# A change to a kernel

A Trainium2 kernel in Tile. Each change is traced through the code before it is run; then its result is given, and at the end why.

## The inputs

From the reference program:

~~~python
D_MODEL = 1024
BATCH = 1
SEQ = 128
DEPTH = 1
DEC_BATCH = 1
DEC_SEQ = 2048
PAST_LEN = 128
GRID_W = 64
MIX_WIDTH = D_MODEL
A_WIDTH = MIX_WIDTH // 2
B_WIDTH = MIX_WIDTH - A_WIDTH
HEAD_DIM = 64
A_HEADS = A_WIDTH // HEAD_DIM
DECAY_LORA = 64
ICLR_LORA = 64
IN_WIDTH = 4 * A_WIDTH + 4 * B_WIDTH
IN_SPLITS = tuple(int(s) for s in np.cumsum([A_WIDTH] * 4 + [B_WIDTH] * 3))
NORM_EPS = 1e-6
GN_EPS = 64e-5
kernel_name = "bidir_rwkv7_shortconv_hybrid_dit_step"
_drawn_inputs = setup_inputs
def setup_inputs(seed: int = 0) -> dict:
    key = jax.random.key(seed)
    ks = jax.random.split(key, 32)
    f32 = jnp.float32
    L = DEPTH
    def nrm(k, shape, s):
        return jax.random.normal(k, shape, f32) * s
    return {
        "x_prompt": nrm(ks[0], (BATCH, SEQ, D_MODEL), 1.0),
        "x_sample": nrm(ks[1], (DEC_BATCH, DEC_SEQ, D_MODEL), 1.0),
        "c": nrm(ks[2], (DEC_BATCH, D_MODEL), 1.0),
        "state_wkv": nrm(ks[3], (DEC_BATCH, DEPTH, 2, A_HEADS, HEAD_DIM, HEAD_DIM), 0.5),
        "c_ctx": nrm(ks[4], (D_MODEL,), 1.0),
        "w_ada": nrm(ks[5], (L, D_MODEL, 3 * D_MODEL), 0.5 * D_MODEL ** -0.5),
        "b_ada": nrm(ks[6], (L, 3 * D_MODEL), 0.02),
        "norm_g": 1.0 + nrm(ks[7], (L, D_MODEL), 0.02),
        "w_in": nrm(ks[8], (L, D_MODEL, IN_WIDTH), D_MODEL ** -0.5),
        "shift_mu": jax.random.uniform(ks[9], (L, 3, A_WIDTH), f32),
        "decay_w0": jax.random.uniform(ks[10], (L, 2, A_WIDTH), f32, -4.0, 1.0),
        "decay_down": nrm(ks[11], (L, 2, D_MODEL, DECAY_LORA), D_MODEL ** -0.5),
        "decay_up": nrm(ks[12], (L, 2, DECAY_LORA, A_WIDTH), 0.5 * DECAY_LORA ** -0.5),
        "iclr_bias": nrm(ks[13], (L, 2, A_WIDTH), 0.5),
        "iclr_down": nrm(ks[14], (L, 2, D_MODEL, ICLR_LORA), D_MODEL ** -0.5),
        "iclr_up": nrm(ks[15], (L, 2, ICLR_LORA, A_WIDTH), 0.5 * ICLR_LORA ** -0.5),
        "kk_scale": 0.85 + nrm(ks[16], (L, A_WIDTH), 0.05),
        "ka_scale": 1.0 + nrm(ks[17], (L, A_WIDTH), 0.05),
        "bonus_rk": nrm(ks[18], (L, A_WIDTH), 0.1),
        "gn_w": 1.0 + nrm(ks[19], (L, A_WIDTH), 0.02),
        "gn_b": nrm(ks[20], (L, A_WIDTH), 0.02),
        "conv_w": nrm(ks[21], (L, 3, B_WIDTH), 3.0 ** -0.5),
        "w_out": nrm(ks[22], (L, MIX_WIDTH, D_MODEL), MIX_WIDTH ** -0.5),
        "final_g": 1.0 + nrm(ks[23], (D_MODEL,), 0.02),
    }
def setup_inputs(seed=0):
    import zlib
    import numpy as np
    out = dict(_drawn_inputs(seed))
    spreads = {}
    factors = {'state_wkv': 8.0, 'gn_w': 8.0, 'gn_b': 8.0, 'final_g': 2.904}
    for name, (base, spread) in spreads.items():
        noise = np.random.default_rng([zlib.crc32(name.encode()), seed]).standard_normal(out[name].shape)
        drawn = base * np.exp(spread * noise) if base else spread * noise
        out[name] = __import__('jax').numpy.asarray(drawn.astype(out[name].dtype))
    for name, factor in factors.items():
        out[name] = (out[name] * factor).astype(out[name].dtype)
    return out
~~~

## The kernel

This version passes the check below. Parts that the changes do not touch are left out, as marked.

~~~python
import numpy as np
from contextlib import ExitStack
import concourse.bass as bass
from concourse import mybir
from concourse.masks import make_identity
F32 = mybir.dt.float32
F32R = mybir.dt.float32r
BF16 = mybir.dt.bfloat16
AF = mybir.ActivationFunctionType
ALU = mybir.AluOpType
PSUM = bass.MemoryType.PSUM
DRAM = bass.MemoryType.DRAM
NT = 2176
NCTX = 128
BLK = [(0, 384), (384, 384), (768, 384), (1152, 384), (1536, 384), (1920, 256)]
THIRD = [(0, 1), (2, 3), (4, 5)]
DEC = 0.6065306597126334
V_MU, V_W0, V_IB, V_KK, V_KA, V_RK, V_GW, V_GB, V_CW, V_NG, V_BSH, V_BSC, V_C, V_CC = (
    0, 12, 20, 28, 32, 36, 40, 44, 48, 60, 68, 76, 84, 92)
NV = 100
D_MU1, D_MUH, D_W0H, D_IBH, D_KA2, D_RKQ, D_GWH, D_GBH, D_CWH = 0, 12, 24, 32, 40, 44, 48, 52, 56
ND = 68
OPS = dict(al0=0, rh0=1, ka0=2, be0=3, be1=0, ka1=1, rh1=2, al1=3)
class Ctx:
    pass
class Pool:
    def __init__(self, K, name, side, bufs=1, space=None):
        kw = dict(space=space) if space else {}
        self.cm = K.tc.tile_pool(name=name, bufs=bufs, side=side, reuse_waits="tile", **kw)
        self.tile = self.cm.__enter__().tile
    def close(self):
        self.cm.__exit__(None, None, None)
UNIT_FIRST = """
# ... lines 34 to 38 left out
UNIT = """
k v1+-1 vs+-2 lb+-2 mx+-1 rc+-1 s0+-1 v2+-1 w0 shv+-1 kA+-1 bb+-2 s1+-1 q0+-2 q1+-2 kk+-1 k1 a0 r1+-1 k2
pp+-1 r2+-1 ov+-1 c+-1 kn+-1 e1+-1 g+-1 ta0 shk gt+-1 kd+-1 ok shr+-1 v or+-1 e2+-1 ka+-1 b0+-1 sq b1+-1
sg+-1 al+-1 a1 hs hb+-1 t0 ls r tv+-1 rh+-1 ta1 w1 vm+-1 ss t1 tp
"""
def phase1(K):
    nc, tc, A, S = K.nc, K.tc, K.A, K.S
    V, G, P, T = nc.vector, nc.gpsimd, nc.scalar, nc.tensor
    cp = Pool(K, "p1c", "left")
    wp = Pool(K, "p1w", "left", 2)
    hl = Pool(K, "p1h", "left", 2)
    tp = Pool(K, "p1t", "left")
    ca = Pool(K, "p1ca", "right")
    hr = Pool(K, "p1hr", "right")
    ta_ = Pool(K, "p1ta", "right")
    pmm = Pool(K, "pmm", "left", 5, PSUM)
    pax = Pool(K, "pax", "right", 3, PSUM)
    idt = cp.tile([128, 128], F32, name="idt")
    make_identity(nc, idt)
    vec = cp.tile([128, NV], F32, name="vec")
    nc.sync.dma_start(vec[:], A["vec"])
    ones = tp.tile([128, 128], F32, tag="pv", name="ones", bufs=1)
    nc.sync.dma_start(ones[:], A["cst"][:, 0:128])
    onr = cp.tile([128, 128], F32R, name="onr")
    V.tensor_copy(onr[:], ones[:])
    onf = cp.tile([128, 128], F32R, name="onf")
    V.tensor_scalar(onf[:], ones[:], 0.0, 1.0, ALU.mult, ALU.add)
    smask = ca.tile([128, 384], F32, name="smask")
    eps = cp.tile([128, 1], F32, name="eps")
    V.memset(eps[:], 1e-6)
    nln2 = cp.tile([128, 1], F32, name="nln2")
    V.memset(nln2[:], -0.6931471805599453)
    one1 = cp.tile([128, 1], F32, name="one1")
    V.memset(one1[:], 1.0)
    dv = cp.tile([128, ND], F32, name="dv")
    def ts(o, i, s1, s2=None, o0=ALU.mult, o1=ALU.add, eng=V):
        if s2 is None:
            eng.tensor_scalar(o, i, s1, None, o0)
        else:
            eng.tensor_scalar(o, i, s1, s2, o0, o1)
# ... lines 79 to 86 left out
    def vcol(i):
        return vec[:, i:i + 1]
    def dcol(i):
        return dv[:, i:i + 1]
    def load_up():
        raw = ta_.tile([128, 2, 2, 512], F32, tag="x", name="upraw", bufs=1)
        for h in range(2):
            nc.sync.dma_start(raw[h * 64:h * 64 + 64], A["wup"].rearrange("n (d p) c -> p n d c", d=2))
        parts = ca.tile([128, 8, 512], F32R, tag="upx", name="ups")
        hi, lo = [parts[:, i:i + 4].rearrange("p (n d) c -> p n d c", d=2) for i in (0, 4)]
        for n in range(2):
            V.tensor_copy(hi[:, n], raw[:, n])
            V.tensor_tensor(lo[:, n], raw[:, n], hi[:, n].bitcast(F32), ALU.subtract)
            for d in range(2):
                up[n, d] = (hi[:, n, d], lo[:, n, d])
    kept = set()
    def load_w(cb):
        if cb in kept:
            w = wp.tile([128, 2, 8, 128], F32R, tag="w", name=f"w{cb}_{K.u()}", bufs=4)
            nc.sync.dma_start(w[:].bitcast(F32), S["wsp"][cb])
            return w
        raw = raw_w(cb)
        w = high_w(cb, raw)
        low_w(cb, raw, w, V)
        return w
    def raw_w(cb):
        raw = wp.tile([128, 8, 128], F32, tag="wr", name=f"wr{cb}_{K.u()}", bufs=2)
        nc.sync.dma_start(raw[:], A["win"][cb])
        return raw
    def high_w(cb, raw):
        w = wp.tile([128, 2, 8, 128], F32R, tag="w", name=f"w{cb}_{K.u()}", bufs=4)
        P.copy(w[:, 0], raw[:])
        return w
    def low_w(cb, raw, w, eng):
        eng.tensor_tensor(w[:, 1], raw[:], w[:, 0].bitcast(F32), ALU.subtract)
        nc.sync.dma_start(S["wsp"][cb], w[:].bitcast(F32))
        kept.add(cb)
    def make_h(j, x):
        t0, n = BLK[j]
        xt, rt = x
        hh = (hr if j in (0, 3) else hl).tile([128, 2, 8, 384], F32R, tag="h", name=f"h{j}")
        hs[j] = hh
        segs = [(0, 128, 1), (128, n, 0)] if j == 0 else [(0, n, 0)]
        for k in range(8):
            if k == 4:
                yield
            gs, sh = gsh[k // 4]
            for a, b, s in segs:
                c = slice(a, b)
                V.scalar_tensor_tensor(xt[:, k, c], xt[:, k, c], gs[:, k % 4, s:s + 1], rt[:, c], ALU.mult, ALU.mult)
                P.activation(hh[:, 0, k, c], xt[:, k, c], AF.Identity, bias=sh[:, k % 4, s:s + 1])
                V.scalar_tensor_tensor(hh[:, 1, k, c], xt[:, k, c], sh[:, k % 4, s:s + 1], hh[:, 0, k, c].bitcast(F32), ALU.add, ALU.subtract)
        yield
    def dense(w, hh, n, nm):
        ps = pmm.tile([128, 384], F32, tag="mm", name=f"mm{nm}_{K.u()}")
        products(ps, w, hh, n, range(8))
        return ps
    def products(ps, w, hh, n, ks):
        for k in ks:
            T.matmul(ps[:, :n], w[:, 0, k], hh[:, 0, k, :n], start=k == 0, stop=False)
            T.matmul(ps[:, :n], w[:, 0, k], hh[:, 1, k, :n], start=False, stop=False)
            T.matmul(ps[:, :n], w[:, 1, k], hh[:, 0, k, :n], start=False, stop=k == 7)
    sc = cp.tile([128, 8, 2], F32, name="silu_c")
    th = tp.tile([128, 8, 2], F32, tag="silth", name="silth")
    cin = vec[:, V_C:V_C + 16].rearrange("p (s k) -> p k s", s=2)
    P.activation(th[:], cin, AF.Tanh, scale=0.5)
    V.scalar_tensor_tensor(sc[:], th[:], 1.0, cin, ALU.add, ALU.mult)
    V.tensor_scalar(sc[:], sc[:], 0.5, None, ALU.mult)
    P.activation(th[:, 0, 0:1], eps[:], AF.Sqrt)
    def load_x(j, pool=ta_, tag="x"):
        t0, n = BLK[j]
        xt = pool.tile([128, 8, 384], F32, tag=tag, name=f"x{j}")
        nc.sync.dma_start(xt[:, :, :n], A["xt"].rearrange("(k p) t -> p k t", p=128)[:, :, t0:t0 + n])
        return xt
    scp = cp.tile([128, 8, 32], F32, name="scp")
    G.memset(scp[:], 0.0)
    V.tensor_copy(scp[:, :, 0:2], sc[:])
    sel = cp.tile([128, 2], F32, name="sel")
    nc.sync.dma_start(sel[:], A["cst"][:, 512:514])
    def mod_rows(ps, wt, ks):
        for i, k in enumerate(ks):
            q = 32 * (k % 4)
            T.matmul(ps[q:q + 32, :], scp[:, k, :], wt[:, i, :], start=k < 4, stop=k >= 4)
    def parts_of(t_, n, nm, eng):
        hi = ta_.tile([128, 384], F32R, tag="hsh", name=f"hsh{nm}", bufs=1)
        lo = ta_.tile([128, 384], F32R, tag="hsl", name=f"hsl{nm}", bufs=1)
        P.copy(hi[:, :n], t_[:, :n])
        eng.tensor_tensor(lo[:, :n], t_[:, :n], hi[:, :n].bitcast(F32), ALU.subtract)
        return hi, lo
    def part_sum(o, t_, n, nm, eng=G):
        hi, lo = parts_of(t_, n, nm, eng)
        ps = pax.tile([128, 384], F32, tag="ax", name=f"ps{nm}")
        T.matmul(ps[:, :n], o[:], hi[:, :n], start=True, stop=False)
        T.matmul(ps[:, :n], o[:], lo[:, :n], start=False, stop=True)
        return ps
    def norm(j, xt, eng=G):
        t0, n = BLK[j]
        acc = ta_.tile([128, 384], F32, tag="sq", name=f"ssq{j}", bufs=1)
        P.activation(acc[:, :n], xt[:, 0, :n], AF.Square)
        for k in range(1, 8):
            sq = ta_.tile([128, 384], F32, tag=("bs", "qq")[k % 2], name=f"sqx{j}_{k}", bufs=1)
            P.activation(sq[:, :n], xt[:, k, :n], AF.Square)
            V.tensor_tensor(acc[:, :n], acc[:, :n], sq[:, :n], ALU.add)
        ps = part_sum(onf, acc, n, f"q{j}", eng)
        rt = ta_.tile([128, 384], F32, tag="kk", name=f"rt{j}", bufs=1)
        P.activation(rt[:, :n], ps[:, :n], AF.Sqrt, bias=eps[:], scale=1.0 / 1024)
        for c in range(0, n, 128):
            V.reciprocal(rt[:, c:c + 128], rt[:, c:c + 128])
        return xt, rt
    hsl = [hr.tile([128, 8, 512], F32, tag="h", name="wadas0")]
    hsl += [hl.tile([128, 12, 512], F32, tag="h", name=f"wadas{i}") for i in range(1, 3)]
    gsh = []
    xb = {}
    hs = {}
    psf = []
    def first_products(ws, ks):
        n = BLK[0][1]
        if ks[0] == 0:
            psf.extend(pmm.tile([128, 384], F32, tag="mm", name=f"mmf{i}_{K.u()}") for i in range(len(ws)))
        for ps, w in zip(psf[-len(ws):], ws):
            products(ps, w, hs[0], n, ks)
    psm = {}
    for i, b in enumerate((0, 2, 1, 3)):
        pr = pmm.tile([128, 512], F32, tag="mm", name=f"psrow{b}")
        for k2 in range(2):
            wt = hsl[i][:, k2 * 4:k2 * 4 + 4] if i < 3 else hsl[k2 + 1][:, 8:12]
            nc.sync.dma_start(wt, A["wada"][b][:, k2 * 4:k2 * 4 + 4])
            mod_rows(pr, wt, range(k2 * 4, k2 * 4 + 4))
        if i == 0:
            x0 = load_x(0)
        if i == 1:
            wlora = [load_w(32), load_w(33)]
            x1 = load_x(1, ca, "upx")
        if i == 2:
            ws0 = [load_w(cb) for cb in (4, 0)]
        rows = tp.tile([128, 512], F32, tag="pv", name=f"modrow{b}", bufs=1)
        V.tensor_copy(rows[:], pr[:])
        hf = b % 2
        if hf not in psm:
            psm[hf] = pax.tile([128, 8, 2], F32, tag="ax", name=f"psmod{hf}")
        for cb in range(4):
            T.matmul(psm[hf][:, b // 2 * 4 + cb, :], rows[:, cb * 128:(cb + 1) * 128], sel[:], start=True, stop=True)
        if b >= 2:
            gs = cp.tile([128, 4, 2], F32, name=f"gs{hf}")
            sh = cp.tile([128, 4, 2], F32, name=f"sh{hf}")
# ... lines 232 to 234 left out
            V.scalar_tensor_tensor(gs[:], gs[:], 1.0, ad(V_NG), ALU.add, ALU.mult)
            gsh.append((gs, sh))
        if i == 0:
            xb[0] = norm(0, x0, V)
        if i == 1:
            h0 = make_h(0, xb[0])
            next(h0)
            xb[1] = norm(1, x1, V)
            first_products(wlora, range(4))
    next(h0)
    first_products(ws0, range(4))
    first_products(wlora + ws0, range(4, 8))
    NRAW = 3
    rawl = [cp.tile([128, 6, 66], F32, name=f"rawl{i}") for i in range(NRAW)]
    rawc = [cp.tile([128, 130], F32, name=f"rawc{i}") for i in range(1)]
# ... lines 250 to 255 left out
    pp = ca.tile([128, 912], F32, name="pp")
# ... lines 257 to 259 left out
    carry = cp.tile([128, 2, 3, 64], F32, name="vcarry")
    cnt = dict(raw=0, rawc=0)
    def rot(lst, key):
        i = cnt[key]
        cnt[key] = i + 1
        return lst[i % len(lst)]
    def lat_off(j):
        return 128 if j == 0 else 0
    def spill(name, g, j, t_, nm):
        t0, n = BLK[j]
        dst = S[f"ops{name[2]}"][OPS[name]] if name in OPS else S[name]
        nc.sync.dma_start(dst[g * 128:(g + 1) * 128, t0:t0 + n], t_[:, :n])
    MI = dict(k=1, r=0, v=2)
    HOME = dict(k=("q1", "sh", 2), r=("q1", "sh", 2), v=("ob", "bsv", 1))
# ... lines 274 to 276 left out
    def recurrence(t3, units, js, lws, pre, following):
        one = lambda u, tag, pool=ta_, b=1, dt=F32: pool.tile([128, 384], dt, tag=tag, name=f"{tag}_{u.g}_{u.j}_{K.u()}", bufs=b)
        two = lambda u, tag: ta_.tile([128, 2, 384], F32, tag=tag, name=f"{tag}_{u.g}_{u.j}_{K.u()}", bufs=1)
        xs = ta_.tile([128, 8, 384], F32, tag="x", name=f"xs{t3}")
        slot = dict(al=xs[:, 0:2], rh=xs[:, 2:4], ka=xs[:, 4:6], be=xs[:, 6:8])
        U = []
        for i, (g, j) in enumerate(units):
            u = Ctx()
            u.g, u.j, u.n, u.lo, u.last = g, j, BLK[j][1], lat_off(j), j == js[-1]
            u.nch = u.n // 64
            u.ps, u.sh, u.q1, u.o, u.rp = {}, {}, {}, {}, {}
            if i == 0 and pre:
                u.ps.update(k=pre[0], r=pre[1])
            U.append(u)
        raws = {}
        asked, split = [], []
        def ask():
            while asked and (len(raws) < 2):
                x, cb = asked.pop(0)
                raws[x] = cb, raw_w(cb)
        def project(x, i):
            if i == len(units):
                following[x] = dense(wts[x], hs[js[0]], BLK[js[0]][1], "cugb"["krvg".index(x)])
                return
            u = U[i]
            if x not in u.ps:
                u.ps[x] = dense(wts[x], hs[u.j], u.n, x)
            if u.last:
                g2 = u.g + 1
                cb = dict(k=4, r=0, v=8, g=12)[x] + g2 if g2 < 4 else dict(k=20, r=24, v=28, g=16)[x]
                if t3:
                    wts[x] = load_w(cb)
                else:
                    asked.append((x, cb))
                    ask()
        def weight(x, i, low):
            if i >= len(units) or not U[i].last or t3:
                return
            cb, raw = raws[x]
            if not low:
                wts[x] = high_w(cb, raw)
            else:
                low_w(cb, raw, wts[x], G if x in "rg" else V)
                del raws[x]
                ask()
        def word(w, i):
            if w in ("k", "r", "v", "g"):
                return project(w, i)
            if i >= len(units):
                return
            if w[0] in "xy" and len(w) == 2:
                return weight(w[1], i, w[0] == "y")
            u = U[i]
            g, j, n, lo, nch = u.g, u.j, u.n, u.lo, u.nch
            lat = lambda t_: t_[:, lo:n].rearrange("p (r c) -> p r c", c=64)
            R = (n - lo) // 64
            if w in ("k1", "r1", "v1"):
                u.rp[w[0]] = rawl["krv".index(w[0])]
                P.copy(u.rp[w[0]][:, :R, 1:65], lat(u.ps[w[0]]))
            elif w in ("k2", "r2", "v2"):
                tag, _, b = HOME[w[0]]
                q1 = u.q1[w[0]] = one(u, tag, tp, b)
                P.activation(q1[:, :n], u.ps[w[0]][:, :n], AF.Identity, scale=dcol(D_MU1 + MI[w[0]] * 4 + g))
            elif w in ("shk", "shr", "shv"):
# ... lines 341 to 343 left out
                G.tensor_tensor(lat(sh_), u.rp[x][:, :R, 0:64], u.rp[x][:, :R, 2:66], ALU.add)
            elif w in ("ok", "or", "ov"):
                x = w[1]
                s_ = u.sh[x]
                if lo:
                    rc = rawc[0]
                    P.copy(rc[:, 1:129], u.ps[x][:, 0:128])
                    V.tensor_tensor(s_[:, 0:128], rc[:, 0:128], rc[:, 2:130], ALU.add)
                o = u.o[x] = one(u, w)
                V.scalar_tensor_tensor(o[:, :n], s_[:, :n], dcol(D_MUH + MI[x] * 4 + g), u.q1[x][:, :n], ALU.mult, ALU.add)
            elif w == "sq":
                u.sq = one(u, "sq")
                P.activation(u.sq[:, :n], u.o["k"][:, :n], AF.Square, scale=vcol(V_KK + g))
            elif w == "kk":
                u.kk = one(u, "kk")
# ... lines 359 to 369 left out
            elif w in ("ss", "bb"):
                hi, lw_ = (u.hs, u.ls) if w == "ss" else (u.hb, u.lb)
                ps = u.ps[w] = pax.tile([128, 384], F32, tag="ax", name=f"ps{w}{g}_{j}")
# ... lines 373 to 380 left out
            elif w in ("w0", "w1", "a0", "a1"):
                which, d = "wa".index(w[0]), int(w[1])
                ps = u.ps[w] = pmm.tile([128, 384], F32, tag="mm", name=f"up{w}_{K.u()}")
# ... lines 384 to 423 left out
                V.scalar_tensor_tensor(slot["be"][:, :, :n], u.ta[:, :, :n], 1.0, both(u.sq, n), ALU.add, ALU.mult)
# ... lines 425 to 434 left out
            elif w == "tv":
                ps = u.ps["tv"] = pax.tile([128, 3, 128], F32, tag="ax", name=f"psv{g}_{j}")
                for m in range(n // 128):
                    T.transpose(ps[:, m, :], u.o["v"][:, m * 128:(m + 1) * 128], idt[:])
            elif w == "vm":
                c0 = 1 if lo else 0
                u.heads = lambda x: x[:, c0:n // 128].rearrange("p i (h c) -> p i h c", h=2)
                u.mn = ta_.tile([128, 3, 2], F32, tag="vmean", name=f"vmean{g}_{j}", bufs=1)
                V.tensor_reduce(u.mn[:, :n // 128 - c0], u.heads(u.ps["tv"]), mybir.AxisListType.X, ALU.add)
            elif w == "vs":
                c0 = 1 if lo else 0
                m = n // 128 - c0
                vt = tp.tile([128, 3, 128], F32, tag="pv", name=f"vt{g}_{j}", bufs=1)
# ... lines 448 to 467 left out
        E = mybir.EngineType
# ... lines 469 to 476 left out
    def groupB(g, j, ws, hh, pre):
        t0, n = BLK[j]
        lo = lat_off(j)
        R = (n - lo) // 64
        tl = lambda tag, b=1: tp.tile([128, 384], F32, tag=tag, name=f"{tag}_{g}_{j}_{K.u()}", bufs=b)
# ... lines 482 to 495 left out
        else:
            pv = tp.tile([128, 8, 64], F32, tag="pv", name=f"pv{g}_{j}", bufs=1)
# ... lines 498 to 519 left out
        bsv = tp.tile([128, 7, 64], F32, tag="bsv", name=f"bsv{g}_{j}", bufs=1)
# ... lines 521 to 538 left out
        ov = tp.tile([128, 7, 64], F32, tag="ob", name=f"ov{g}_{j}", bufs=1)
# ... lines 540 to 549 left out
        V.tensor_tensor(ov[:, :m, :], ov[:, :m, :], bsv[:, r0 - 1:r0 - 1 + m, :], ALU.mult)
        tok = t0 + lo - 64 * (2 - r0)
        nc.sync.dma_start(S["mixT"][512 + g * 128:640 + g * 128, tok:tok + 64 * m], ov[:, :m, :])
    def gate_rows():
        for b in range(2):
            pr = pmm.tile([128, 512], F32, tag="mm", name=f"psgr{b}")
            for k2 in range(4):
                wt = wp.tile([128, 2, 512], F32, tag="wr", name=f"wgate{b}{k2}", bufs=2)
                nc.sync.dma_start(wt[:], A["wada"][4 + b][:, k2 * 2:k2 * 2 + 2])
                mod_rows(pr, wt, (k2 * 2, k2 * 2 + 1))
                yield
            rows = tp.tile([128, 512], F32, tag="pv", name=f"gaterow{b}", bufs=1)
            P.copy(rows[:], pr[:])
            pg = pmm.tile([2, 512], F32, tag="mm", name=f"psgate{b}")
            T.matmul(pg[:], sel[:], rows[:], start=True, stop=True)
            gr = tp.tile([2, 512], F32, tag="pv", name=f"gate{b}", bufs=1)
            nc.sync.dma_start(gr[:], A["bgate"][:, b * 512:(b + 1) * 512].broadcast_to((2, 512)))
            V.tensor_tensor(gr[:], pg[:], gr[:], ALU.add)
            nc.sync.dma_start(S["gate"][:, b * 512:(b + 1) * 512], gr[:])
    def first_states():
        for d in range(2):
            x = tp.tile([64, 8, 64], F32, tag="pv", name=f"st0_{d}", bufs=1)
            nc.sync.dma_start(x[:], A["st0"][:, d])
            mn = cp.tile([64, 8], F32, name=f"st0m{d}")
            V.tensor_reduce(mn[:], x[:], mybir.AxisListType.X, ALU.add)
            V.scalar_tensor_tensor(x[:], mn[:].unsqueeze(2).broadcast_to((64, 8, 64)), -1.0 / 64, x[:], ALU.mult, ALU.add)
            nc.sync.dma_start(S["st0c"][:, d], x[:])
            yield
    up = {}
    def run(gen):
        for _ in gen:
            pass
    def lora_down(j, wd, wi, pre):
        n = BLK[j][1]
        nm = j % 2
        lw = [ta_.tile([128, 384], F32R, tag=f"lw{i}_{nm}", name=f"lw{i}_{j}") for i in range(4)]
        for which, (w, fn) in enumerate(((wd, AF.Tanh), (wi, AF.Copy))):
            ps = pre[which] if pre else dense(w, hs[j], n, f"l{which}")
            f = ta_.tile([128, 384], F32, tag="sq", name=f"lf{which}_{j}", bufs=1)
            P.activation(f[:, :n], ps[:, :n], fn)
            for d in range(2):
                a, b = slice(d * 64, d * 64 + 64), slice(64 - d * 64, 128 - d * 64)
                t_ = lw[which * 2 + d]
                V.tensor_copy(t_[a, :n], f[a, :n])
                V.tensor_tensor(t_[b, :n], f[a, :n], t_[a, :n].bitcast(F32), ALU.subtract)
        return lw
    for t3, js in enumerate(THIRD):
        wd, wi = wlora if t3 == 0 else (load_w(32), load_w(33))
        lws = {}
        pre = {}
        for j in js:
            if j not in hs:
                if t3 == 0:
                    pre[0] = psf[2:]
                    ws = ws0 + [load_w(cb) for cb in (8, 12)]
                    nc.sync.dma_start(smask[:], A["cst"][:, 128:512])
                run(make_h(j, xb[j]))
            lws[j] = lora_down(j, wd, wi, psf[:2] if j == 0 else None)
        if t3 == 0:
            load_up()
        if t3:
            ws = [load_w(cb) for cb in (4, 0, 8, 12)]
        wts = dict(zip("krvg", ws))
        following = {}
        recurrence(t3, [(g, j) for g in range(4) for j in js], js, lws, pre.pop(0, None), following)
        early = gate_rows() if t3 == 0 else first_states() if t3 == 1 else iter(())
        if t3 == 2:
            for p in (pax, ta_, hr, ca):
                p.close()
            early = K.early()
        for g in range(4):
            ws = [load_w(cb + g) for cb in (20, 24, 28, 16)] if g else [wts[x] for x in "krvg"]
            for j in js:
                groupB(g, j, ws, hs[j], following)
                following = {}
                for _ in range(4 if t3 == 2 else 1):
                    next(early, None)
            if g == 1 and t3 < 2:
                j, j2 = THIRD[t3 + 1]
                run(make_h(j, norm(j, load_x(j))))
                xb[j2] = norm(j2, load_x(j2))
        for _ in early:
            pass
    for p in (pmm, tp, hl, wp, cp):
        p.close()
def layout(I):
    f = lambda n: np.asarray(I[n], np.float32)
    x = np.ascontiguousarray(np.concatenate([f("x_prompt")[0], f("x_sample")[0]], 0))
    xt = np.ascontiguousarray(x.T)
    w = f("w_in")[0]
    dn = [np.concatenate([f(n)[0, 0], f(n)[0, 1]], 1) for n in ("decay_down", "iclr_down")]
# ... lines 641 to 648 left out
    vec = np.ascontiguousarray(np.concatenate(rows).reshape(NV, 128).T)
    cst = np.zeros((128, 519), np.float32)
    cst[:64, :64] = 1
    cst[64:, 64:128] = 1
    for s in range(2):
        cst[s::32, 512 + s] = 1
        cst[np.arange(128) // 32 % 2 == s, 514 + s] = 1
    odd = np.arange(128) // 16 % 2
    cst[:, 516], cst[:, 517], cst[:, 518] = 1 - odd, odd, odd - 1
    cst[:, 128:512] = (np.arange(384) % 64 != 0).astype(np.float32)
    return dict(x=x, xt=xt, win=win, wup=wup, wada=wada, vec=vec, cst=cst)
SCR = {}
for _d in range(2):
# ... lines 662 to 664 left out
NST = 17
LA = 3
EARLY = -9
SEQ = """
# ... lines 669 to 675 left out
IN_PM = "E001 E011 E101 E110 Fm1 Gm1 Qm0 Qm1 X1".split()
IN_S = "T U W".split()
FIXED = 13
LATE = """
# ... lines 680 to 726 left out
def phase2(K):
    nc, tc, A, S = K.nc, K.tc, K.A, K.S
    V, G, P, T = nc.vector, nc.gpsimd, nc.scalar, nc.tensor
    D = nc.sync.dma_start
    MF, MG, ME = (0, 1), (0, 1), (2, 3)
    B = Ctx()
    O = Ctx()
    O.scaled = None
    def setup_first():
# ... lines 736 to 739 left out
        B.msk = O.r0.tile([128, 4, 128], F32, name="msk")
        B.mkg = O.r0.tile([128, 2, 128], F32, name="mkg")
# ... lines 742 to 745 left out
        B.I2 = O.r0.tile([128, 64], F32, name="I2")
        D(B.I2[:], A["i2"])
        B.idt = O.r0.tile([128, 128], F32, name="idt2")
        D(B.idt[:], A["idt"])
        B.hm = O.r0.tile([128, 2], F32, name="hm")
        D(B.hm[:], A["cst"][:, 514:516])
        B.ph = O.r0.tile([128, 3], F32, name="ph")
        D(B.ph[:], A["cst"][:, 516:519])
        B.slots = []
# ... lines 755 to 757 left out
    def new_slot(pool):
        i = len(B.slots)
        B.slots.append([tuple(pool.tile([128, 8, w], F32, tag=f"{n}{i}{d}", name=f"{n}{i}{d}", bufs=1) for n, w in (("F", 128), ("GA", 128), ("Q", 64))) for d in range(2)])
    def spare(i, name, dt):
        tags = ["F10", "GA10", "F11", "GA11", "F00", "F01", "GA00", "GA01"]
        if i >= 8:
            return O.rI.tile([128, 1024], dt, tag="ab", name=name, bufs=2)
        return O.r0.tile([128, 1024], dt, tag=tags[i], name=name, bufs=1)
    def setup_rest():
# ... lines 767 to 773 left out
        vec = cp.tile([128, 4], F32, name="vec2")
        D(vec[:], A["vec"][:, V_GW:V_GW + 4])
        B.gwh = cp.tile([128, 4], F32, name="gwh")
        V.tensor_scalar(B.gwh[:], vec[:], 0.5, None, ALU.mult)
        B.geps = cp.tile([128, 1], F32, name="geps")
        V.memset(B.geps[:], 64e-5)
        B.pc = cp.tile([64, 2, 8, 34], F32, name="pc")
# ... lines 781 to 785 left out
        B.zb = O.l1.tile([128, 16, 64], F32, name="zb")
        zero(B.zb)
    def ring(pool, n, shape, name, init=None):
        l = [pool.tile(shape, F32, name=f"{name}{i}") for i in range(n)]
        if init:
            for t_ in l:
                init(t_)
        def get():
            l.append(l.pop(0))
            return l[-1]
        get.tiles = l
        return get
    def copy(k, dst, src, negate=False):
        if negate:
            if k in ON_DVE:
                V.tensor_scalar(dst, src, -1.0, None, ALU.mult)
            else:
                P.activation(dst, src, AF.Copy, scale=-1.0)
        else:
            (V.tensor_copy if k in ON_DVE else P.copy)(dst, src)
    def zero(t_):
        G.memset(t_[:], 0.0)
    i2b = lambda n: B.I2[:].unsqueeze(1).broadcast_to((128, n, 64))
    def presetR(t_):
        V.tensor_copy(t_[:, 4], i2b(8))
    def presetS(t_):
        for hd in range(2):
            V.tensor_copy(t_[0:64, 0, hd], B.I2[0:64].unsqueeze(1).broadcast_to((64, 8, 64)))
    def tl(shape, tag, b, pool=None, dt=F32):
        return (pool or O.l0).tile(shape, dt, tag=tag, name=f"{tag}_{K.u()}", bufs=b)
# ... lines 816 to 820 left out
    def load(dst, d, k, units, part):
        a, b = part.start, part.stop
        p, c0 = units[0]
        n = len(units)
        src = S[f"ops{d}"][k]
        if p == units[-1][0]:
            D(dst[part], src[p * 128 + a:p * 128 + b, c0 * 64:(c0 + n) * 64].rearrange("p (u t) -> p u t", t=64))
        else:
            src = src[p * 128:(p + n // 2) * 128, 0:128].rearrange("(g p) t -> p g t", p=128)[part]
            for u in range(2):
                D(dst[part].rearrange("p (g u) t -> p u g t", u=2)[:, u], src[:, :, u * 64:u * 64 + 64])
    def load_v(dst, units):
        if units[0][0] == units[-1][0]:
            p, c0 = units[0]
            D(dst.rearrange("t u h v -> t u (h v)"), S["vt"][c0 * 64:(c0 + 8) * 64, p * 128:(p + 1) * 128].rearrange("(u t) c -> t u c", t=64))
        else:
            for u in range(2):
                D(dst.rearrange("t (g u) h v -> t u g (h v)", u=2)[:, u], S["vt"][u * 64:u * 64 + 64, :].rearrange("t (g c) -> t g c", g=4))
    H0, H1, FULL = slice(0, 64), slice(64, 128), slice(0, 128)
    def load_stk(t_, g, k):
        p, c0 = g.units[0]
        src = S[f"ops{g.d}"][k]
        if p == g.units[-1][0]:
            D(t_[0:64, 1].rearrange("c h u t -> c h (u t)"), src[p * 128:p * 128 + 128, c0 * 64:(c0 + 8) * 64].rearrange("(h c) t -> c h t", h=2))
            return
        for i in range(4):
            D(t_[0:64, 1, :, 2 * i:2 * i + 2].rearrange("c h u t -> c h (u t)"), src[i * 128:i * 128 + 128, c0 * 64:(c0 + 2) * 64].rearrange("(h c) t -> c h t", h=2))
    def half(g, n):
        h = n if g.d == 0 else 1 - n
        return slice(h * 4, h * 4 + 4)
    ynew = {}
    sts = {}
    held = {}
# ... lines 854 to 856 left out
    def stage(s):
        if s in sts:
            return sts[s]
        st = sts[s] = Ctx()
        st.g = []
        st.fin = None
        for d, units, blk in stages[s]:
            g = Ctx()
            g.d, g.units, g.blk = d, units, blk
            g.E, g.ps, g.sp = {}, {}, {}
            st.g.append(g)
        return st
    def pool_of(name, s):
        if K.body == EARLY or name in IN_PM and s < dict(E=14, X=15).get(name[0], NST):
            return O.pm, "m"
        return (O.pS, "S") if name in IN_S else (O.p2, "s")
    def psum(name, s, shape):
        pool, tag = pool_of(name, s)
        return pool.tile(shape, F32, tag=tag, name=f"ps{name}_{s}_{K.u()}")
# ... lines 876 to 888 left out
    def tiles(dst, w, x):
        for a in range(4):
            for h, hr_ in enumerate((H0, H1)):
                for e, er in enumerate((H0, H1)):
                    u = 2 * a + e
                    T.matmul(dst(h, a, er), w[hr_, u, :], x(hr_, u), start=True, stop=True)
    def product(name, s, st, gi):
        g = st.g[gi]
        rr = g.rr
        ps = g.ps[name[0]] = [psum(name, s, [128, 4, 128]) for _ in range(2)]
        if name[0] == "Q":
            tiles(lambda h, a, er: ps[h][er, a, 0:64], rr[:, 3], lambda hr_, u: rr[hr_, 4, u, :])
            return
        w, x = (rr[:, 0], rr[:, 4:1:-2]) if name[0] == "F" else (rr[:, 3], rr[:, 1::-1])
        tiles(lambda h, a, er: ps[h][er, a, :].rearrange("p (a b) -> p a b", b=64), w, lambda hr_, u: x[hr_, :, u, :])
    def masked(dst, ps, mask, c0):
        for h in range(2):
            V.tensor_tensor(dst[:, h * 4:h * 4 + 4, c0:], ps[h][:, :, c0:], mask[:, c0:].unsqueeze(1).broadcast_to((128, 4, 128 - c0)), ALU.mult)
    def m_evict(name, s, st, gi):
        g = st.g[gi]
        ps = g.ps[name[0]]
        if name[:2] == "Ge":
            masked(g.GA, ps, B.mkg[:, MG[g.d]], 0)
        elif name[:2] == "Fe":
            masked(g.F, ps, B.msk[:, MF[g.d]], 64)
        else:
            dst = g.Q if name[0] == "Q" else g.F
            for h in range(2):
                P.copy(dst[:, h * 4:h * 4 + 4, 0:64], ps[h][:, :, 0:64])
    def diag(name, s, st, gi):
        g = st.g[gi]
        if not hasattr(st, "dg"):
            st.dg = tl([128, 16, 32], "dg", 1, O.rI)
        V.scalar_tensor_tensor(st.dg[:, gi * 8:gi * 8 + 8], g.GA[:, :, 96:128], B.hm[:, 1:2], g.GA[:, :, 64:96], ALU.mult, ALU.add)
    def turn(name, s, st, gi):
        st.ab = tl([128, 32, 32], "ab", 2, O.rI)
        V.transpose(st.ab[:].rearrange("p j i -> p i j"), st.dg[:].rearrange("p u i -> p i u").unsqueeze(2).broadcast_to((128, 32, 2, 16)))
    def pairs(ab):
        return ab[:].rearrange("p j i -> p (j i)")[:, 1:1024:66]
    def begin(name, s, st, gi):
        st.zt = tl([128, 16, 32], "zt", 2, O.rI)
        zf = st.zt[:].rearrange("p a b -> p (a b)")
        P.activation(zf.rearrange("p (a b) -> p a b", b=128), B.idt[:].unsqueeze(1).broadcast_to((128, 4, 128)), AF.Copy, scale=0.0)
        P.copy(zf[:, 0:512:34], B.ph[:, 0:1].broadcast_to((128, 16)))
        P.activation(zf[:, 1:512:34], pairs(st.ab), AF.Identity, bias=B.ph[:, 1:2], scale=B.ph[:, 2:3])
    def pre(name, s, st, gi):
        ab = st.ab
        tv = st.dg[:].rearrange("p u i -> p (u i)").rearrange("p (j m) -> p j m", m=16)
        V.tensor_tensor(tv, ab[:, :, 0:32:2], pairs(ab).unsqueeze(1).broadcast_to((128, 32, 16)), ALU.mult)
        V.tensor_tensor(ab[:, :, 1:32:2], ab[:, :, 1:32:2], tv, ALU.subtract)
    def inverse(name, s, st, gi):
        ab, zt = st.ab, st.zt
        tmp = tl([128, 256], "ztmp", 1, O.rI)
        for m in range(15):
            j, kn, n = 2 * m, m + 1, 30 - 2 * m
            tv = tmp[:, :kn * 2 * n].rearrange("p (q r i) -> p q r i", r=2, i=n)
            G.tensor_tensor(tv, ab[:, j:j + 2, j + 2:32].unsqueeze(1).broadcast_to((128, kn, 2, n)),
                            zt[:, :kn, j:j + 2].unsqueeze(3).broadcast_to((128, kn, 2, n)), ALU.mult)
            for r in range(2):
                G.tensor_tensor(zt[:, :kn, j + 2:32], zt[:, :kn, j + 2:32], tv[:, :, r], ALU.subtract)
    rows = [(slice(sl * 64, sl * 64 + 32), slice(sl * 64 + 32, sl * 64 + 64)) for sl in range(2)]
    def zrows(name, s, st, gi):
        if name == "zr":
            st.zr = tl([128, 16, 32], "zr", 1, O.l1)
            V.transpose(st.zr[:].rearrange("p u (q h) -> p q h u", h=2), st.zt[:].rearrange("p q i -> p (q i)"))
        else:
            st.zd = tl([128, 16, 32], "zd", 1, O.l1)
            V.transpose(st.zd[:], st.zr[:])
    def zcopies(name, s, st, gi):
        for r in rows:
            b = int(name[1])
            P.copy(B.zb[r[b], :, b * 32:b * 32 + 32], st.zd[r[b]])
# ... lines 961 to 977 left out
    def load_fs(s, st, gi):
        g = st.g[gi]
        g.fs = B.fs.tiles[gi]
        load_stk(g.fs, g, 2)
    def load_gs(s, st, gi):
        g = st.g[gi]
        g.gs = (B.gs2 if s % 2 and s < NST - 3 else B.gs).tiles[gi]
        load_stk(g.gs, g, 1)
    def load_sv(s, st, gi):
        g = st.g[gi]
        g.sv = tl([128, 8, 2, 64], "sv", 4)
        load_v(g.sv[64:128], g.units)
        d, (p, c) = g.d, g.units[0 if g.d == 0 else 7]
        if g.blk is not None and c == (2 if d == 0 else 33):
            g.init = g.sv[0:64, 0 if d == 0 else 7]
            D(g.init, S["st0c"][:, d, 2 * p:2 * p + 2, :])
    def gcopies(name, s, st, gi):
        g = st.g[gi]
        e = int(name[2])
        er = (H0, H1)[e]
        stack = lambda b: g.gs[64:128, b].rearrange("p h u t -> p (h u) t")[:, e::2]
        P.copy(stack(1), g.GA[er, :, 0:64])
        P.copy(stack(0), g.Q[er])
    def solve(name, s, st, gi):
        g = st.g[gi]
        if name[:2] != "Xc":
            px = g.ps["X"] = [psum(name, s, [128, 4, 128]) for _ in range(2)]
            for a in range(4):
                for e, er in enumerate((H0, H1)):
                    for hd, hr_ in enumerate((H0, H1)):
                        T.matmul(px[e][hr_, a, :], B.zb[er, gi * 8 + hd * 4 + a, :], g.F[er, hd * 4 + a, :], start=True, stop=True)
            return
        e = int(name[2])
        for hd, hr_ in enumerate((H0, H1)):
            P.activation(g.fs[64:128, :, hd, e::2], g.ps["X"][e][hr_].rearrange("p a (b t) -> p b a t", b=2), AF.Copy, scale=-1.0)
# ... lines 1013 to 1030 left out
    def unit(g, i):
        u = i % 4 * 2 + i // 4 if g.blk is None else i
        return u if g.d == 0 else 7 - u
    def state(name, s, st, gi):
# ... lines 1035 to 1046 left out
        if i // 4 not in g.sp:
            g.sp[i // 4] = O.pS.tile([128, 4, 2, 64], F32, tag="S", name=f"psS{s}_{gi}_{i}")
# ... lines 1049 to 1082 left out
        ps = g.sp.pop(k)
# ... lines 1084 to 1105 left out
        def fetch(nm, t_):
            if blk is None:
                D(t_[:].rearrange("p (g t) -> p g t", t=128), S[nm][:, 0:128].rearrange("(g p) t -> p g t", p=128))
            else:
                D(t_[:], S[nm][p * 128:(p + 1) * 128, t0:t0 + 512])
# ... lines 1111 to 1151 left out
        K.mixed[blk] = K.mixed.get(blk, 0) + 1
    K.mixed = {}
    K.body = EARLY
    def ending(name, s, st, gi):
        if name == "fw":
            st.fin = ends[pend.pop(0)] if pend else None
        if st.fin is not None:
            next(st.fin, None)
    DO = dict(Gm=product, Qm=product, Fm=product, Ge=m_evict, Qe=m_evict, Fa=m_evict, Fe=m_evict, dg=diag, ab=turn, zi=begin, pre=pre, I=inverse,
              zr=zrows, zd=zrows, c0=zcopies, c1=zcopies, U=merge, bu=merge, W=merge, n=merge, gh=gcopies, X=solve, Xc=solve,
              E=operator, Ev=operator, S=state, sv=scaled, y=outputs,
              fw=ending, fr=ending, fq=ending, fm=ending, T=ending, fy=ending, fa=ending)
    LOAD = dict(L=load_rr, gsL=load_gs, fsL=load_fs, svL=load_sv)
    SOLO = "ab zi pre I zr zd c0 c1 U bu W n fw fr fq fm T fy fa".split()
# ... lines 1166 to 1178 left out
    def first(s):
        for gi in range(2):
            do(f"L{gi}", s)
        for kinds in (("Gm", "Ge", "dg"), ("Qm", "Qe"), ("Fm", "Fa", "Fe")):
            for gi in range(2):
                for k in kinds:
                    do(f"{k}{gi}", s)
                yield
        for k in ("ab", "zi", "pre", "I"):
            do(k, s)
    def early():
        setup_first()
        for s in range(2):
            yield from first(s)
    seq = [(w.split("+")[0], int(w.split("+")[1]) if "+" in w else 0) for w in SEQ.split()]
    def order_of(bodies):
        single = lambda n, t: t >= NST - 2 and (n[:2] == "gh" or n[:3] == "gsL")
        return [(b, n, b + d) for b in bodies for n, d in seq if 0 <= b + d < NST and not single(n, b + d)]
# ... lines 1197 to 1206 left out
        K.body = FIXED
# ... lines 1208 to 1230 left out
    K.early, K.main, K.spare = early, main, spare
# ... lines 1232 to 1249 left out
def phase3(K):
    nc, tc, A, S = K.nc, K.tc, K.A, K.S
    V, G, P, T = nc.vector, nc.gpsimd, nc.scalar, nc.tensor
    D = nc.sync.dma_start
    O = Ctx()
    wk, raws, mts, pss, z0, zs, xs, sss = {}, {}, {}, {}, {}, {}, {}, {}
    CONV, ATT = (4, 5, 6, 7), (0, 1, 2, 3)
    TILES = [5, 6, 7, 8, 9, 10, 11, 12, 0, 13, 14, 15, 16, 1, 2, 3, 4]
    AHEAD = TILES[:3]
    HALF = [slice(0, 512), slice(512, 1024)]
    def begin():
        O.r = Pool(K, "p3r", "right")
        O.pr = Pool(K, "p3pr", "right", 2, PSUM)
        for k in CONV:
            wk[k] = [O.r.tile([128, 1024], F32R, name=f"wo{a}{k}") for a in "hl"]
        z0[AHEAD[0]] = O.r.tile([128, 1024], F32, name="z0_0")
    def w_load(k):
        raws["w", k] = O.r.tile([128, 1024], F32, tag="raw", name=f"woraw{k}", bufs=2)
        D(raws["w", k][:], A["wout"][k * 128:(k + 1) * 128, :])
    def w_high(k):
        if k in ATT:
            wk[k] = [K.spare((8, 9, 4, 5, 0, 1, 2, 3)[k * 2 + n], f"wo{a}{k}", F32R) for n, a in enumerate("hl")]
        P.copy(wk[k][0][:], raws["w", k][:])
    def w_low(k):
        hi, lo = wk[k]
        (V if k in CONV else G).tensor_tensor(lo[:], raws.pop(("w", k))[:], hi[:].bitcast(F32), ALU.subtract)
    def m_load(a):
        def f(i):
            k0 = CONV[0] if a == "c" else ATT[0]
            mx = raws[a, i] = O.r.tile([128, 4, 128], F32, tag="raw", name=f"mx{a}{i}", bufs=2)
            D(mx[:], S["mixT"].rearrange("(k p) t -> p k t", p=128)[:, k0:k0 + 4, i * 128:i * 128 + 128])
        return f
    def m_high(a):
        def f(i):
            pool, b = (O.r, 1) if a == "c" else (O.l, 2)
            mts[a, i] = [pool.tile([128, 4, 128], F32R, tag=f"m{n}{a}", name=f"m{n}{a}{i}", bufs=b) for n in "hl"]
            P.copy(mts[a, i][0][:], raws[a, i][:])
        return f
    def m_low(a):
        def f(i):
            mh, ml = mts[a, i]
            V.tensor_tensor(ml[:], raws.pop((a, i))[:], mh[:].bitcast(F32), ALU.subtract)
        return f
    def products(ps, ms, cs, ks, start, stop):
        mh, ml = ms
        for n, k in enumerate(ks):
            hi, lo = wk[k]
            T.matmul(ps[:], mh[:, n], hi[:, cs], start=start and n == 0, stop=False)
            T.matmul(ps[:], mh[:, n], lo[:, cs], start=False, stop=False)
            T.matmul(ps[:], ml[:, n], hi[:, cs], start=False, stop=stop and n == 3)
    def ahead(h):
        def f(i):
            ps = pss[h, i] = O.pr.tile([128, 512], F32, tag="u", name=f"psa{i}_{h}")
            products(ps, mts["c", i], HALF[h], CONV, True, True)
        return f
    def ahead_out(h):
        def f(i):
            if i not in z0:
                z0[i] = K.spare(5 + len(z0), f"z0_{i}", F32)
            P.copy(z0[i][:, HALF[h]], pss.pop((h, i))[:])
        return f
    def tl(shape, tag, i, dt=F32, b=2):
        return O.l.tile(shape, dt, tag=tag, name=f"{tag}{i}", bufs=b)
    def begin_left():
        O.l = Pool(K, "p3l", "left")
        O.pl = Pool(K, "p3pl", "left", 2, PSUM)
        O.gb = O.l.tile([128, 2, 1024], F32, name="gb")
        O.fg = O.l.tile([128, 1024], F32, name="fg")
        O.eps = O.l.tile([128, 1], F32, name="eps3")
        for s in range(2):
            D(O.gb[:, s], S["gate"][s:s + 1, :].broadcast_to((128, 1024)))
        D(O.fg[:], A["fg"].broadcast_to((128, 1024)))
        G.memset(O.eps[:], 1e-6)
    def x_load(i):
        xs[i] = tl([128, 1024], "x3", i)
        D(xs[i][:], A["x"][i * 128:i * 128 + 128, :])
    def conv_part(h, pool):
        def f(i):
            ps = pss[h, i] = getattr(O, pool).tile([128, 512], F32, tag="u", name=f"psu{i}_{h}")
            if i not in z0:
                products(ps, mts["c", i], HALF[h], CONV, True, False)
        return f
    def att_part(h):
        def f(i):
            assert K.mixed[(i - 1) // 4 if i else None] == (4 if i else 1)
            products(pss[h, i], mts["a", i], HALF[h], ATT, i in z0, True)
        return f
    def gated(h):
        def f(i):
            cs = HALF[h]
            if h == 0:
                zs[i] = tl([128, 1024], "z", i)
            z, ps = zs[i], pss.pop((h, i))
            s = 0 if i else 1
            if i in z0:
                V.tensor_tensor(z[:, cs], ps[:], z0[i][:, cs], ALU.add)
                V.tensor_tensor(z[:, cs], z[:, cs], O.gb[:, s, cs], ALU.mult)
            else:
                V.tensor_tensor(z[:, cs], ps[:], O.gb[:, s, cs], ALU.mult)
        return f
    def added(h):
        def f(i):
            cs = HALF[h]
            (V if i == TILES[-1] else G).tensor_tensor(zs[i][:, cs], zs[i][:, cs], xs[i][:, cs], ALU.add)
        return f
    def squares(h):
        def f(i):
            if h == 0:
                sss[i] = tl([128, 2], "ss", i)
            sq = tl([128, 512], "sq", f"{i}_{h}", b=1)
            P.activation(sq[:], zs[i][:, HALF[h]], AF.Square, accum_out=sss[i][:, h:h + 1])
        return f
    def square_sum(i):
        V.tensor_tensor(sss[i][:, 0:1], sss[i][:, 0:1], sss[i][:, 1:2], ALU.add)
    def root(i):
        P.activation(sss[i][:, 0:1], sss[i][:, 0:1], AF.Sqrt, bias=O.eps[:], scale=1.0 / 1024)
    def inverse_root(i):
        V.reciprocal(sss[i][:, 0:1], sss[i][:, 0:1])
    def out(i):
        z = zs.pop(i)
        for cs in HALF if i == TILES[-1] else [slice(0, 1024)]:
            V.scalar_tensor_tensor(z[:, cs], z[:, cs], sss[i][:, 0:1], O.fg[:, cs], ALU.mult, ALU.mult)
            D(S["y"][i * 128:i * 128 + 128, cs], z[:, cs])
    def end():
        for p in (O.pl, O.pr, O.l, O.r):
            p.close()
    K.last = dict(R=lambda _=0: begin(), Lo=lambda _=0: begin_left(), end=end, CL=w_load, CH=w_high, CD=w_low, WL=w_load, WH=w_high, WD=w_low,
                  AL=m_load("c"), AH=m_high("c"), AD=m_low("c"), cL=m_load("c"), cH=m_high("c"), cD=m_low("c"),
# ... lines 1378 to 1381 left out
def layout3(I):
    f = lambda n: np.asarray(I[n], np.float32)
    return dict(wout=np.ascontiguousarray(f("w_out")[0]), bgate=np.ascontiguousarray(f("b_ada")[:, 2048:]),
                fg=np.ascontiguousarray(f("final_g")[None]))
def build(nc, tc, A, outs):
    K = Ctx()
    K.nc, K.tc, K.A = nc, tc, A
    n = [0]
    def u():
        n[0] += 1
        return n[0]
    K.u = u
    K.S = dict(outs)
# ... lines 1395 to 1402 left out
def kernel(**inputs):
# ... lines 1404 to 1406 left out
    L = {**layout(inputs), **layout2(inputs), **layout3(inputs)}
    nc = _bacc.Bacc("TRN2", target_bir_lowering=False, num_devices=1)
    arrays = {f"in_{k}": v for k, v in L.items()}
    A = {k: nc.dram_tensor(f"in_{k}", v.shape, F32, kind="ExternalInput").ap() for k, v in L.items()}
    outs = {"y": nc.dram_tensor("out_y", (NT, 1024), F32, kind="ExternalOutput").ap(),
            "nst": nc.dram_tensor("out_nst", (64, 2, 8, 64), F32, kind="ExternalOutput").ap()}
# ... lines 1413 to 1418 left out
~~~

## The check

Each version is built for the chip and then run in the instruction-level simulator with its race detector on. The run must end, and the outputs must be finite and agree with the reference within bounds. A version can fail by a data race, a semaphore race, a deadlock, NaN or inf, wrong values, a read of memory that it has not written, or a refusal by the build. The simulator fills memory that was never written with NaN and refuses most reads of bytes that still belong to an earlier tile. Tile gives a tile its slot at its first write; tiles of one tag take their slots in the order in which the code first writes them, while other ready work may be reordered; a deadlock over slots is found when the kernel is built.

## Change 1, to the kernel above

~~~diff
--- before.py
+++ after.py
@@ -95,8 +95,8 @@
         parts = ca.tile([128, 8, 512], F32R, tag="upx", name="ups")
         hi, lo = [parts[:, i:i + 4].rearrange("p (n d) c -> p n d c", d=2) for i in (0, 4)]
         for n in range(2):
-            V.tensor_copy(hi[:, n], raw[:, n])
-            V.tensor_tensor(lo[:, n], raw[:, n], hi[:, n].bitcast(F32), ALU.subtract)
+            P.copy(hi[:, n], raw[:, n])
+            G.tensor_tensor(lo[:, n], raw[:, n], hi[:, n].bitcast(F32), ALU.subtract)
             for d in range(2):
                 up[n, d] = (hi[:, n, d], lo[:, n, d])
     kept = set()
@@ -113,8 +113,8 @@
         raw = wp.tile([128, 8, 128], F32, tag="wr", name=f"wr{cb}_{K.u()}", bufs=2)
         nc.sync.dma_start(raw[:], A["win"][cb])
         return raw
-    def high_w(cb, raw):
-        w = wp.tile([128, 2, 8, 128], F32R, tag="w", name=f"w{cb}_{K.u()}", bufs=4)
+    def high_w(cb, raw, w=None):
+        w = w or wp.tile([128, 2, 8, 128], F32R, tag="w", name=f"w{cb}_{K.u()}", bufs=4)
         P.copy(w[:, 0], raw[:])
         return w
     def low_w(cb, raw, w, eng):
@@ -199,11 +199,11 @@
     xb = {}
     hs = {}
     psf = []
-    def first_products(ws, ks):
+    def first_products(ws, ks, at=None):
         n = BLK[0][1]
         if ks[0] == 0:
             psf.extend(pmm.tile([128, 384], F32, tag="mm", name=f"mmf{i}_{K.u()}") for i in range(len(ws)))
-        for ps, w in zip(psf[-len(ws):], ws):
+        for ps, w in zip(psf[-len(ws):] if at is None else psf[at:], ws):
             products(ps, w, hs[0], n, ks)
     psm = {}
     for i, b in enumerate((0, 2, 1, 3)):
@@ -216,9 +216,10 @@
             x0 = load_x(0)
         if i == 1:
             wlora = [load_w(32), load_w(33)]
-            x1 = load_x(1, ca, "upx")
-        if i == 2:
-            ws0 = [load_w(cb) for cb in (4, 0)]
+        if i == 3:
+            ws0 = [load_w(4)]
+            x1 = load_x(1, hl, "h")
+            ws0.append(load_w(0))
         rows = tp.tile([128, 512], F32, tag="pv", name=f"modrow{b}", bufs=1)
         V.tensor_copy(rows[:], pr[:])
         hf = b % 2
@@ -239,11 +240,11 @@
         if i == 1:
             h0 = make_h(0, xb[0])
             next(h0)
-            xb[1] = norm(1, x1, V)
             first_products(wlora, range(4))
     next(h0)
-    first_products(ws0, range(4))
-    first_products(wlora + ws0, range(4, 8))
+    first_products(wlora, range(4, 8), 0)
+    first_products(ws0, range(8))
+    xb[1] = norm(1, x1, V)
     NRAW = 3
     rawl = [cp.tile([128, 6, 66], F32, name=f"rawl{i}") for i in range(NRAW)]
     rawc = [cp.tile([128, 130], F32, name=f"rawc{i}") for i in range(1)]
@@ -277,7 +278,7 @@
     def recurrence(t3, units, js, lws, pre, following):
         one = lambda u, tag, pool=ta_, b=1, dt=F32: pool.tile([128, 384], dt, tag=tag, name=f"{tag}_{u.g}_{u.j}_{K.u()}", bufs=b)
         two = lambda u, tag: ta_.tile([128, 2, 384], F32, tag=tag, name=f"{tag}_{u.g}_{u.j}_{K.u()}", bufs=1)
-        xs = ta_.tile([128, 8, 384], F32, tag="x", name=f"xs{t3}")
+        xs = ta_.tile([128, 8, 384], F32, tag="x", name=f"xs{t3}") if t3 else hl.tile([128, 8, 384], F32, tag="h", name=f"xs{t3}")
         slot = dict(al=xs[:, 0:2], rh=xs[:, 2:4], ka=xs[:, 4:6], be=xs[:, 6:8])
         U = []
         for i, (g, j) in enumerate(units):
@@ -299,6 +300,9 @@
                 following[x] = dense(wts[x], hs[js[0]], BLK[js[0]][1], "cugb"["krvg".index(x)])
                 return
             u = U[i]
+            if u.j not in lws:
+                lws[u.j] = lora_down(u.j, *wlora, None)
+                wts["g"] = load_w(12)
             if x not in u.ps:
                 u.ps[x] = dense(wts[x], hs[u.j], u.n, x)
             if u.last:
@@ -585,7 +589,7 @@
         lw = [ta_.tile([128, 384], F32R, tag=f"lw{i}_{nm}", name=f"lw{i}_{j}") for i in range(4)]
         for which, (w, fn) in enumerate(((wd, AF.Tanh), (wi, AF.Copy))):
             ps = pre[which] if pre else dense(w, hs[j], n, f"l{which}")
-            f = ta_.tile([128, 384], F32, tag="sq", name=f"lf{which}_{j}", bufs=1)
+            f = ta_.tile([128, 384], F32, tag="bs", name=f"lf{which}_{j}", bufs=1)
             P.activation(f[:, :n], ps[:, :n], fn)
             for d in range(2):
                 a, b = slice(d * 64, d * 64 + 64), slice(64 - d * 64, 128 - d * 64)
@@ -599,14 +603,17 @@
         pre = {}
         for j in js:
             if j not in hs:
-                if t3 == 0:
-                    pre[0] = psf[2:]
-                    ws = ws0 + [load_w(cb) for cb in (8, 12)]
-                    nc.sync.dma_start(smask[:], A["cst"][:, 128:512])
                 run(make_h(j, xb[j]))
-            lws[j] = lora_down(j, wd, wi, psf[:2] if j == 0 else None)
-        if t3 == 0:
-            load_up()
+            if t3 or j == 0:
+                lws[j] = lora_down(j, wd, wi, psf[:2] if j == 0 else None)
+            if t3 == 0 and j == 0:
+                pre[0] = psf[2:]
+                nc.sync.dma_start(smask[:], A["cst"][:, 128:512])
+                load_up()
+                raw = raw_w(8)
+                wv = high_w(8, raw, ta_.tile([128, 2, 8, 128], F32R, tag="x", name="wv"))
+                low_w(8, raw, wv, G)
+                ws = ws0 + [wv, None]
         if t3:
             ws = [load_w(cb) for cb in (4, 0, 8, 12)]
         wts = dict(zip("krvg", ws))
~~~

### Trace

1. The diff, in order.
 - `load_up`: high half moves to `P.copy`, low half to `G.tensor_tensor` (tiles `upraw`, `ups`).
 - `high_w`: optional destination tile.
 - `first_products`: optional start index `at` into `psf`.
 - `x1` leaves `ca` tag "upx" for `hl` tag "h" and is loaded at i == 3; `ws0` also loads at i == 3.
 - `norm(1, ...)` moves after the products; products regrouped.
 - `xs0` moves to `hl` tag "h".
 - `project` runs `lora_down` late and loads weight 12.
 - `lora_down`: `f` moves from "sq" to "bs".
 - The third loop: `load_up`, `wv` in `ta_` tag "x", and `None` for g.

2. `load_up` operands. `raw` is SBUF F32 and `hi`, `lo` are SBUF F32R. The Trainium skill's GPSIMD page bars that engine from PSUM only, and no operand here is PSUM. `low_w` already forms the same subtraction on G for r and g. `lo` reads `hi` across engines, and Tile supplies that semaphore. `upraw` takes the single "x" slot after `x0`; the last readers of `x0` are in the second `next(h0)`, emitted earlier. Closed.

3. Does `w = w or wp.tile(...)` choose correctly? Every old caller passes nothing, giving the pool tile. `wv` is a tile object of nonzero shape, so it should be taken as given. Its size is 2*8*128*4 = 8192 B; the "x" slot is 8*384*4 = 12288 B. It fits.

4. Product grouping. At i == 1, `first_products(wlora, range(4))` extends `psf` to two tiles and issues k 0..3 with start at k == 0. After `next(h0)`, `range(4, 8), 0` has `ks[0] == 4`, so nothing is added, and `psf[0:]` pairs two tiles with two weights, ending with stop at k == 7. Then `range(8)` adds two tiles, and `psf[-2:]` pairs them with w4 and w0. Each group has its own bank, so no start clears another group's bits. `hs[0]` has k 0..3 from the first `next` and 4..7 from the second. `psf[:2]` goes to `lora_down(0)`, and `psf[2:]` is k, r for unit 0. Correct.

5. Does `x1` overwrite live modulation weights? `hl` "h" has two slots: A = wadas1, B = wadas2, each 12*512*4 = 24576 B. At i == 3 the loop reads `hsl[1][:, 8:12]` at k2 = 0 and `hsl[2][:, 8:12]` at k2 = 1, both before `load_x(1, hl, "h")`. `x1` needs 12288 B and takes A once wadas1's matmuls release it. `h1` takes B. While `make_h(1)` runs, `x1` in A and `h1` in B are both live: exactly two.

6. `xs0` follows in tag "h". `x1`'s last readers are in `make_h(1)`, emitted before `recurrence`, so `xs0` takes A. At g == 1 of `groupB`, `make_h(2)` wants a slot while `h1` holds B; the whole recurrence is already emitted, so A is free for `h2`. In the middle third `h4` takes `h1`'s slot, and `h5` takes `h2`'s at the start of the last. `xs1` and `xs2` stay in `ta_`. No circular wait.

7. "x" in `ta_` is now x0, upraw, wv, x2, x3, xs1, x4, x5, xs2. `wv` is read by v products of units 0 and 1 and by its spill, all emitted before `load_x(2)`. The v weight of group 1 comes from `high_w(9, ...)` in the ordinary tag. Closed.

8. The norm tiles. `rt1` shares single slot "kk" with `rt0`. It is now written after both halves of `make_h(0)`, then read by `make_h(1)` before any recurrence `kk`. `norm(1)` uses "sq", "bs", "qq", "hsh" and "hsl" in turn, each earlier holder finishing first. `pax` has three banks: psmod0, psmod1, psq0; psq1 follows releases already emitted.

9. The "w" tag has four slots: w32, w33, w4, w0. The lora weights must now last until unit 1. `wv` is elsewhere and w12 is not asked for yet, so four suffice. At `project("k", 1)`, `lora_down(1, *wlora, None)` reads w32 and w33, then `load_w(12)` takes a freed slot. A spare remains for w5, and each later weight follows its predecessor's last project. The "wr" tag has two slots: wr12 is consumed before wr5 is asked for, and `len(raws) < 2` bounds the rest.

10. Could `None` be used as g? In `UNIT`, `k` is first at offset 0 and `g+-1` comes later, so body 1 runs k(1), filling `wts["g"]`, before g(0). `UNIT_FIRST` and the loop that selects it are left out; whether they place g(0) before k(1) cannot be read. `w0` and `a0` of unit 1 also follow k(1) in `UNIT`, so `lws[1]` exists. `lws` is the very dict the loop passed in; `wlora` and `lora_down` are bound before the call. Printed order is sound.

11. PSUM count at k(1). By `UNIT`, r0 and v0 remain live, since `r1+-1`, `r2+-1`, `or+-1`, `v1+-1`, `v2+-1` and `ov+-1` follow. k0 is finished by `ok` in body 0. l0 and l1 are each drained by `P.activation(f...)` before the next step, so five `pmm` banks hold r0, v0, l0, l1 and k1 even without any reuse. `pax` is untouched here.

12. Why "bs" for `f`? At k(1), `u.sq` of unit 0 is still needed by the later `slot["be"]` line, so "sq" in its one slot could cause a circular wait. "bs" is used by `norm` at the same shape. Its recurrence uses are in left-out lines, so an older live "bs" cannot be ruled in or out; none is printed. The lora outputs use `lw0_1`..`lw3_1`, unused before in this third. Both halves of each are written before w/a products.

13. The later thirds. `if t3 or j == 0` restores the old path, and 32, 33, 4, 0, 8 and 12 are all in `kept` because each passed `low_w`. Tile orders the `wsp` DRAM write before its read. `smask` is loaded before recurrence.

14. Weighing. No printed line yields a fault. The riskiest new access is the g product through `wts["g"]`, initially `None`; `wts["g"] = load_w(12)` inside k(1), ahead of `g+-1`, closes it for the printed order. Remaining doubt lies in the hidden `UNIT_FIRST` and hidden "bs" users. The forecast is that the version passes.

Verdict before the run: it passes the check (chance of passing: 80 in 100).

### Result

The version passed the check. It also gave the right result on a Trainium2 chip.

## Why change 1 passed

A near version deadlocked:

~~~text
DeadlockException: Deadlock detected!
Tile wr1_43_774 (needed by I-775, InstDMACopy from kernel.py::114) is waiting for a slot of tag 'wr' of pool 'p1w' (bufs=2); all of that tag's slots are held by wr12_29_664, wr5_32_695.
Tile lf0_1_627 (needed by I-628, InstActivation from kernel.py::594) is waiting for a slot of tag 'sq' of pool 'p1ta' (bufs=1); all of that tag's slots are held by sq_0_0_19_552.
Tile mmk_31_670 (needed by I-671, InstMatmult from kernel.py::146) is waiting for a slot of tag 'mm' of pool 'pmm' (bufs=5); all of that tag's slots are held by mmf1_12_381, mml0_27_602, mml1_28_633, mmv_25_567, upw1_23_561.
[cut]
~~~

From that version to this one (the hunks that bear on the fault; 4 others are left out):

~~~diff
--- before.py
+++ after.py
@@ -591,5 +590,5 @@
         for which, (w, fn) in enumerate(((wd, AF.Tanh), (wi, AF.Copy))):
             ps = pre[which] if pre else dense(w, hs[j], n, f"l{which}")
-            f = ta_.tile([128, 384], F32, tag="sq", name=f"lf{which}_{j}", bufs=1)
+            f = ta_.tile([128, 384], F32, tag="bs", name=f"lf{which}_{j}", bufs=1)
             P.activation(f[:, :n], ps[:, :n], fn)
             for d in range(2):
~~~

The easiest place to break is the late call `lws[u.j] = lora_down(u.j, *wlora, None)` inside `project`, while unit 0 is half done. `f = ta_.tile([128, 384], F32, tag="bs", ...)` keeps it right. In the original kernel the scratch `f` could use "sq", because `lora_down` ran before `recurrence` made any `u.sq`.

The near version kept "sq" with the late call. Its message says `lf0_1_627` waits for the only "sq" slot, held by `sq_0_0_19_552`. That tile is still read by the later line `both(u.sq, n)` for `slot["be"]`. Without `f`, the bank of `mml0_27_602` is not drained, and `mmk_31_670` waits with all five "mm" banks held by `mmf1_12`, `mml0_27`, `mml1_28`, `mmv_25` and `upw1_23`. What keeps the `slot["be"]` line from running first, and so closes the circle, is not shown: the message is cut, and `UNIT_FIRST` and the lines around that one are left out. In `UNIT`, the a-projections of unit 0 come before `k` of unit 1, so a bank queued behind `mmk_31_670` cannot be read as the missing link. The `wr1_43_774` entry looks like a consequence.

The deciding rule, from the message and the statement of the check, is that a tile gets a tag's slot in code order and only after the holder is released. The 4 other differing hunks are not printed, so what they change cannot be judged here; the printed hunk is the one that takes `lf0_1_627` off the slot it waits for.

The trace in hindsight. The forecast was right. Step 12 decided it: it saw that "sq" is live until `slot["be"]` and could close a circle. Step 14 then named the `None` weight as riskiest, which the near run does not support.

Step 11 is false in "five `pmm` banks hold r0, v0, l0, l1 and k1 even without any reuse". The message lists r0 (`mmf1_12`), v0, l0, l1 and `upw1_23` as the five holders, with k1 as a sixth tile waiting. Reuse of a drained bank is therefore needed, and "bs" permits it.

Steps 10 and 12 rested on left-out lines (`UNIT_FIRST` and the "bs" users). The result settles both doubts.

To carry over. When a helper is moved into the middle of a software-pipelined unit, check each single-slot scratch tag it writes against tiles of that tag still awaiting a later reader, and count every PSUM bank then held, including those of the unit's other projections.
